# Two-layer hybrid attention, pooling, convolution and gated-merge block with adaptive modulation

A Trainium2 kernel in Tile, and a series of changes to it. Each change is traced through the code, then its result is given.

`run` walks a list of `Step` objects; the Sync queue loads each weight unit into a `raw` tile, and ScalarE and VectorE split values into F32R high and low parts with `split`. `mm3` then sums three TensorE products in a PSUM tile of tag `b`, and a step's `post` evacuates it. Almost every activation lives in one of 73 SBUF slots of tag `u`; VectorE work passed to `defer` waits in `dq` until the next `flush`. In `layer_out`, `evac` scales each of the 16 output blocks into `zg` and sums their squares in `sums["zz"]`, except that layer 1's last square is kept in `sums["last"]`; `tail0` and `tail1` turn that sum into a per-token factor and add the residual. Semaphores generated from the recorded tile accesses order the engines.

## The inputs

The reference program's inputs, by name, type and shape:

~~~text
x: float32 [1, 256, 2048]
c: float32 [1, 2048]
ctx: float32 [1, 256, 2048]
c_ctx: float32 [2048]
w_ada: float32 [2, 2048, 6144]
b_ada: float32 [2, 6144]
g_pre: float32 [2, 2048]
g_post: float32 [2, 2048]
w_in: float32 [2, 2048, 14080]
na_rpb: float32 [2, 8, 15, 31]
pool_w: float32 [2, 4, 128, 128]
pool_scale: float32 [2, 512]
q_norm: float32 [2, 64]
k_norm: float32 [2, 64]
conv_w: float32 [2, 31, 512]
conv_b: float32 [2, 512]
conv_ln_g: float32 [2, 512]
conv_ln_b: float32 [2, 512]
conv_pw: float32 [2, 512, 512]
w_branch: float32 [2, 4, 512, 2048]
w_out: float32 [2, 2048, 2048]
~~~

## The kernel

This version passes the check below. Parts that the changes do not touch are left out, as marked.

~~~python
from contextlib import ExitStack
from collections import deque
import numpy as np
import concourse.bass as bass
import concourse.tile as tile
from concourse import mybir
from concourse._compat import with_exitstack
F32 = mybir.dt.float32
F32R = mybir.dt.float32r
AF = mybir.ActivationFunctionType
ALU = mybir.AluOpType
AX = mybir.AxisListType
D = 2048
NK = 16
EPS = 1e-6
TAPS = 31
POOLS = (2, 4, 8, 16)
PARTS = (("a_k", 512), ("a_v", 512), ("c_k", 128), ("c_v", 128), ("a_q", 512), ("c_q", 512),
         ("a_gate", 512), ("b_in", 512), ("b_gate", 512), ("c_gate", 512), ("d_glu", 1024),
         ("d_gate", 512), ("merge", 8192))
OFF = {}
_o = 0
# ... lines 23 to 25 left out
KO = ([("b_in", i) for i in range(4)] + [("a_k", i) for i in range(3)],
      [("b_in", i) for i in range(4)] + [("b_gate", i) for i in range(4)])
GLU = [("d_glu", i + 4 * s) for i in range(4) for s in range(2)]
def _seq(*names):
    r = []
    for n in names:
        r += GLU if n == "d_glu" else [(n, i) for i in range(dict(PARTS)[n] // 128)]
    return r
PROJ = ([("a_k", 3)] + _seq("a_q", "a_v", "b_gate", "c_k", "c_v", "c_q", "a_gate", "c_gate",
                                       "d_glu"),
        _seq("d_glu", "a_q", "c_q", "a_k", "a_v", "c_k", "c_v", "a_gate", "c_gate"))
LATE = _seq("d_gate")
ADA_AT = ("a_gate", "c_gate", "d_glu")
CONV_AT = ((2, 2), (0, 12))
MORDER = ((1, 0, 2, 3), (1, 3, 0, 2))
BR = "abcd"
CST = {}
# ... lines 43 to 47 left out
NCST = _o
class Step:
    __slots__ = ("unit", "half", "mm", "post", "pre", "pulls", "again", "cap")
    def __init__(self, unit, half, mm, post=None, pre=None, pulls=("", ""), again=False, cap=1.9):
        self.unit, self.half, self.mm, self.post, self.pre = unit, half, mm, post, pre
        self.pulls, self.again, self.cap = pulls, again, cap
class Unit:
    def __init__(self, src, widths, raw="raw", split="w", keep=False):
        self.src, self.widths, self.keep = src, widths, keep
        self.rpool, self.spool = raw, split
        self.raw = None
        self.hi = {}
        self.lo = {}
class Kernel:
    NU = 73
    NRAW = 3
    NHI, NLO, LOOK = 4, 3, 3
    SLOW = 12
    KEPT = 14
    EARLY = (6, 14)
    def __init__(self, ctx, tc, a, out):
        self.tc, self.nc, self.a, self.out = tc, tc.nc, a, out
        nc = tc.nc
        self.V, self.S, self.T, self.G = nc.vector, nc.scalar, nc.tensor, nc.gpsimd
        pool = lambda n, b, **k: ctx.enter_context(tc.tile_pool(name=n, bufs=b, **k))
        self.cp = pool("const", 1)
        self.rp = pool("raw", self.NRAW)
        self.hp = pool("whi", self.NHI)
        self.lp = pool("wlo", self.NLO)
        self.up = pool("u", self.NU)
        self.sp = pool("small", 10)
        self.pp = pool("ps", 8, space=bass.MemoryType.PSUM)
        self.n = 0
        self.prog = []
        self.units = []
        self.side = deque()
        self.back = deque()
        self.later_q = []
        self.dq = []
    def nm(self, p):
        self.n += 1
        return f"{p}{self.n}"
    def u(self, p="u", dt=F32):
        return self.up.tile([128, 512], dt, name=self.nm(p), tag="u")
    def us(self, n, T, p="u", dt=F32):
        if T == 512:
            return [self.u(p, dt)[:, :] for _ in range(n)]
        r = []
        while len(r) < n:
            t = self.u(p, dt)
            r += [t[:, 0:256], t[:, 256:512]]
        return r[:n]
    def ps(self, p="p"):
        return self.pp.tile([128, 512], F32, name=self.nm(p), tag="b")
    def sm(self, n):
        return self.sp.tile([128, 64], F32, name=self.nm("sm"), tag="sm")[:, 0:n]
    def const(self, name, w, dt=F32):
        return self.cp.tile([128, w], dt, name=name)
    def defer(self, fn):
        self.dq.append(fn)
    def flush(self):
        q, self.dq = self.dq, []
        for fn in q:
            fn()
    def spend(self, w):
        c = w * 0.00105 + 0.2
        self.spent += c
        if self.spent + c > self.cap:
            self.spent = 0
            return True
        return False
    def split(self, hi, lo, src, lag=False):
        self.S.copy(hi, src)
        sub = lambda: self.V.tensor_tensor(lo, src, hi.bitcast(F32), ALU.subtract)
        self.defer(sub) if lag else sub()
    def mm3(self, out, wh, wl, xh, xl, first, last):
        mm = self.T.matmul
        mm(out, wh, xh, start=first, stop=False)
        mm(out, wh, xl, start=False, stop=False)
        mm(out, wl, xh, start=False, stop=last)
    def cst(self, l, name, i=0, n=1):
        o, _ = CST[name]
        return self.cs[:, l * NCST + o + i:l * NCST + o + i + n]
    def rstd(self, src, n, inv):
        V = self.V
        v, s, r, t = (self.sm(n) for _ in range(4))
        V.tensor_scalar(v, src, inv, EPS, ALU.mult, ALU.add)
        self.S.activation(s, v, AF.Sqrt)
        V.reciprocal(r, s)
        V.tensor_tensor(t, r, r, ALU.mult)
        V.tensor_tensor(t, t, v, ALU.mult)
        V.tensor_scalar(t, t, -0.5, 1.5, ALU.mult, ALU.add)
        V.tensor_tensor(r, r, t, ALU.mult)
        return r
    def tok_sums(self, acc, T, out):
        accs = acc if isinstance(acc, list) else [acc]
        for j in range(T // 128):
            for i, a in enumerate(accs):
                self.T.matmul(out[:, 2 * j:2 * j + 2], a[:, j * 128:(j + 1) * 128], self.ones[:, 0:2],
                              start=i == 0, stop=i == len(accs) - 1)
    def tok_bcast(self, r, T, out, step=2):
        for j in range(T // 128):
            self.T.matmul(out[:, j * 128:(j + 1) * 128], r[:, step * j:step * j + 1].to_broadcast([128, 128]),
                          self.ident, is_transpose=True)
    def add(self, unit, half, mm, **k):
        if unit not in self.units[-2:]:
            self.units.append(unit)
        self.prog.append(Step(unit, half, mm, **k))
    def later(self, d, fn):
        self.later_q.append([self.j + d, fn])
    def pull(self, q):
        i = 0
        while i < len(q):
            try:
                light = next(q[i])
            except StopIteration:
                del q[i]
                continue
            i += 1
            if not light:
                break
        return i > 0
# ... lines 170 to 179 left out
    def raw_dma(self, i):
        x = self.units[i]
        n = sum(x.widths)
        x.raw = self.u("raw") if x.rpool == "u" else self.rp.tile([128, 2048], F32, name=self.nm("raw"), tag="raw")
        self.nc.sync.dma_start(x.raw[:, 0:n], x.src)
    def run(self):
        self.log = []
        prog = self.prog
        left = {id(x): len(x.widths) for x in self.units}
        nd, nh, nl, busy = 3, 0, 0, 3
        post = []
        def dmas():
            nonlocal nd, busy
            while nd < len(self.units) and (self.units[nd].rpool == "u" or busy < self.NRAW):
                busy += self.units[nd].rpool != "u"
                self.raw_dma(nd)
                nd += 1
        def ahead(i, n):
            if i >= len(prog) or i > self.j + (self.LOOK if self.j > self.SLOW else 1) or prog[i].unit.raw is None:
                return False
            if prog[i].again or prog[i].unit.spool == "u":
                return True
            return len({(id(p.unit), p.half) for p in prog[self.j:i + 1] if p.unit.spool == "w"}) <= n
        def piece(i, pool, n, dt_op):
            x, h = prog[i].unit, prog[i].half
            w, o = x.widths[h], sum(x.widths[:h])
            if x.spool == "w":
                t = [pool.tile([128, 1024], F32R, name=self.nm(n), tag=n)[:, 0:w]]
            else:
                t = [self.u(n, F32R)[:, 0:512] for _ in range(w // 512)]
            w //= len(t)
            for k, d in enumerate(t):
                dt_op(d, x.raw[:, o + k * w:o + (k + 1) * w], k)
            return t
        def hi_op(i):
            x, h = prog[i].unit, prog[i].half
            if prog[i].again:
                return
            x.hi[h] = piece(i, self.hp, "wh", lambda d, r, k: self.S.copy(d, r))
# ... lines 219 to 229 left out
        self.setup()
        for self.j, st in enumerate(prog):
            self.flush()
            while ahead(nl, self.NLO) or nl <= self.j:
# ... lines 234 to 258 left out
                st.mm(hi, lo, part)
            if st.post:
                post.append(st.post)
        self.flush()
        for fn in post:
            fn()
        self.flush()
        return self.log
    def setup(self):
        nc, a, V, S = self.nc, self.a, self.V, self.S
        self.cs = self.const("cs", 2 * NCST)
        self.ct = self.const("ct", 32)
        self.ident = self.const("ident", 128)
        self.onesr = self.const("onesr", 128, F32R)
        self.ones = self.const("ones", 128)
        self.perm = self.const("perm", 128)
        self.hsum = self.const("hsum", 50, F32R)
        self.row1 = self.const("row1", 32, F32R)
        self.sx = self.const("sx", 8)
        self.ab = [self.const(f"ab{l}", 64) for l in range(2)]
        self.gg = [self.const(f"gg{l}", 32) for l in range(2)]
        self.sc = self.const("sc", 32)
        self.sc4 = self.const("sc4", 64, F32R)
        self.hlf = self.const("hlf", 2 * (4 * TAPS + 8))
        nc.sync.dma_start(self.ct, a["cT"])
        self.x = []
        for k in range(NK):
            t = self.u("x")
            nc.sync.dma_start(t, a["xT"][k])
            self.x.append(t)
        for i, n in enumerate(("ident", "cst", "perm")):
            nc.sync.dma_start(self.cs if n == "cst" else getattr(self, n), a[n])
            self.raw_dma(i)
        hsum = self.u("heads")
        nc.sync.dma_start(hsum[:, 0:96], a["hsum"])
        V.memset(self.ones, 1.0)
        th = self.sm(32)
        S.activation(th, self.ct, AF.Tanh, scale=0.5)
# ... lines 297 to 300 left out
        V.tensor_tensor(s4[:, :, 1], self.sc, s4[:, :, 0].bitcast(F32), ALU.subtract)
        sq = None
        for k in range(NK):
            t = self.u("sq")
            S.activation(t, self.x[k], AF.Square)
            if k:
                V.tensor_tensor(sq, sq, t, ALU.add)
            else:
                sq = t
        st = {}
        def sums():
            p = st["p"] = self.ps()
            self.tok_sums(sq, 512, p)
        def rstd():
            V.tensor_copy(self.sx, st["p"][:, 0:8])
            st["r"] = self.rstd(self.sx, 8, 1.0 / D)
        def bcast():
            p = st["p"] = self.ps()
            self.tok_bcast(st["r"], 512, p)
        def copy():
            self.R = self.u("R")
            S.copy(self.R, st.pop("p"))
        self.j = 0
        for i, fn in zip((0, 2, 4, 5), (sums, rstd, bcast, copy)):
            self.later(i, fn)
        V.tensor_copy(self.onesr, self.ones)
        self.later(4, lambda: self.setup_consts(hsum))
    def setup_consts(self, hsum):
        V = self.V
# ... lines 330 to 335 left out
    def mod_cols(self, l, k, scale, shift):
        ab = self.ab[l].rearrange("p (k c s) -> p k c s", c=2, s=2)
        self.V.tensor_scalar(ab[:, k, 0, :], scale, self.cst(l, "b_scale", k), self.cst(l, "g_pre", k),
                             ALU.add, ALU.mult)
        self.V.tensor_scalar(ab[:, k, 1, :], shift, self.cst(l, "b_shift", k), None, ALU.add)
    def modulate(self, l, k, s, out, xn):
        ab = self.ab[l].rearrange("p (k c s) -> p k c s", c=2, s=2)
        self.S.activation(out, xn, AF.Identity, scale=ab[:, k, 0, s:s + 1], bias=ab[:, k, 1, s:s + 1])
    def startup(self):
        V, S, T = self.V, self.S, self.T
        self.hh, self.hl = [None] * NK, [None] * NK
        def build(k):
            xn = self.x[k]
            for s in range(2):
                self.modulate(0, k, s, xn[:, s * 256:(s + 1) * 256], xn[:, s * 256:(s + 1) * 256])
            hi, lo = self.u("hh", F32R), self.u("hl", F32R)
            self.split(hi, lo, xn, lag=True)
            self.hh[k], self.hl[k] = [hi[:, :]], [lo[:, :]]
            self.x[k] = None
        pa = {}
        def ada(g, q, half):
            def mm(hi, lo, i):
                if q == 0 and half == 0 and i == 0:
                    pa[g] = self.ps("pa")
                rb = 4 * q + 2 * half + i
                w = self.sc4[:, 4 * rb:4 * rb + 4]
                T.matmul(pa[g][0:4, :], w, hi[i], start=rb == 0, stop=False)
                T.matmul(pa[g][0:4, :], w, lo[i], start=False, stop=rb == 15)
            return mm
        def ada_post(g):
            def post():
                row = self.u("row")
                S.copy(row[0:4, :], pa.pop(g)[0:4, :])
                def cols():
                    pc = self.ps()
                    for j in range(4):
                        T.matmul(pc[:, 4 * j:4 * j + 4], row[0:4, j * 128:(j + 1) * 128], self.ident[0:4, 0:4],
                                 is_transpose=True)
                    for i in range(2):
                        V.tensor_tensor(self.x[2 * g + i], self.x[2 * g + i], self.R, ALU.mult)
# ... lines 376 to 388 left out
        def kout(k, h):
            def mm(hi, lo, part):
                for c in (((0, 1), (2, 3)), ((4, 5), (6,)))[h][part]:
                    if k == 0:
                        pk[c] = self.ps("pk")
                    s = slice((c - 4 * h) * 128, (c - 4 * h + 1) * 128)
                    self.mm3(pk[c], hi[:, s], lo[:, s], self.hh[k][0], self.hl[k][0], k == 0, k == 15)
            return mm
        def kpost():
            for c, (n, i) in enumerate(KO[0]):
                self.store(0, n, i, pk[c])
            self.side.append(self.pool_task(0))
        def add_ada(g, q):
            x = Unit(self.a["ada0"][4 * g + q], [1024, 1024], split="u")
            for half in range(2):
                last = q == 3 and half == 1
                self.add(x, half, ada(g, q, half), post=ada_post(g) if last else None)
        def add_k():
            for k in range(NK):
                for h in range(2):
                    x = Unit(self.a[f"wk0{h}"][k], [512 - 128 * h], raw="u")
                    self.add(x, 0, kout(k, h), post=kpost if k == 15 and h else None)
                    yield
# ... lines 412 to 419 left out
    def store(self, l, n, i, p):
        V, S = self.V, self.S
        L = self.L
        T = L["T"] if n not in ("a_k", "a_v", "c_k", "c_v") else 512
# ... lines 424 to 428 left out
            def gate():
                V.scalar_tensor_tensor(t, t, 1.0, p, ALU.add, ALU.mult)
                L["gate"][b, i] = t
                self.try_gate(b, i)
# ... lines 433 to 446 left out
    def slot(self, key, i, T, dt=F32):
        L = self.L
# ... lines 449 to 454 left out
    def try_gate(self, b, i):
        L = self.L
        if (b, i) in L["gate"] and (b, i) in L["outr"] and (b, i) not in L["done"]:
            t = L["gate"].pop((b, i))
            o = L["outr"][b, i]
            self.V.scalar_tensor_tensor(o, t, 0.5, o, ALU.mult, ALU.mult)
            L["done"].add((b, i))
    def out_ready(self, b, i, o):
        self.L["outr"][b, i] = o
        self.try_gate(b, i)
    def proj_mm(self, box, xh, xl, T, half, nk=8):
        def mm(hi, lo, part):
            if half == 0 and part == 0:
                box.append(self.ps("pm"))
            XH, XL = xh(), xl()
# ... lines 470 to 482 left out
    def pool_task(self, l):
        L, V, S, T = self.L, self.V, self.S, self.T
        W = L["T"]
# ... lines 486 to 495 left out
        def tick():
            for q in fins:
                if q:
                    q.popleft()()
        def finish(g, acc):
            d = {}
            def parts():
                d["h"], d["l"] = self.us(1, W, "dh", F32R)[0], self.us(1, W, "dl", F32R)[0]
                self.split(d["h"], d["l"], acc, lag=True)
            def mm():
                d["p"] = self.ps()[:, 0:W]
                s = slice(g * 128, (g + 1) * 128)
                self.mm3(d["p"], ph[:, s], pl[:, s], d["h"], d["l"], True, True)
            def evac():
                o = self.slot("ob", g, W)
                S.activation(o, d.pop("p"), AF.Copy, scale=self.cst(l, "pool_scale", g))
                self.defer(lambda: self.out_ready("b", g, o))
# ... lines 513 to 541 left out
    def conv_task(self, l):
        L, V, S, T = self.L, self.V, self.S, self.T
        W = L["T"]
# ... lines 545 to 606 left out
        for i in range(7):
            if i < 4:
                V.tensor_tensor(accs[i], accs[i], p, ALU.mult)
            if 0 <= i - 2 < 4:
                a = accs[i - 2]
                V.tensor_scalar(a, a, self.cst(l, "ln_g", i - 2), self.cst(l, "ln_b", i - 2), ALU.mult, ALU.add)
                V.scalar_tensor_tensor(a, th[i - 2], 1.0, a, ALU.add, ALU.mult)
                th[i - 2] = None
            if 0 <= i - 3 < 4:
                self.split(sh[i - 3], sl[i - 3], accs[i - 3], lag=True)
                accs[i - 3] = None
            if 0 <= i - 1 < 4:
                c = i - 1
                th[c] = self.us(1, W, "th")[0]
                S.activation(th[c], accs[c], AF.Tanh, scale=hlf[:, 124 + c:125 + c], bias=hlf[:, 128 + c:129 + c])
            yield
        L["conv"] = sh, sl
        self.hold = False
    def conv_pw(self, l):
        x = Unit(self.a["convpw"][l], [1024, 1024])
        def mm(half):
            def f(hi, lo, part):
                L = self.L
                W = L["T"]
# ... lines 631 to 639 left out
        def post(half):
            def f():
                L = self.L
# ... lines 643 to 651 left out
    def attn(self, units):
        n = len(units)
        at = lambda i: units[i] if 0 <= i < n else None
        units[0]["prep"][0]()
# ... lines 656 to 682 left out
                self.att_tr(y, 1)
            if x:
                self.att_norm(x)
            yield
    def att_s(self, x):
        q, kd, kl = (x["pair"][n][x["row"] // 64] for n in ("q", "kd", "kl"))
        if x["lat"]:
            ss = [self.ps("s")[:, :] for _ in range(2)]
        else:
            p = self.ps("s")
            ss = [p[:, 0:256], p[:, 256:512]]
        q0, k0 = (0, 0) if x["lat"] else (256, 256)
        for t in range(2):
            c = slice(q0 + t * 128, q0 + (t + 1) * 128)
            self.T.matmul(ss[t], q[:, c], kd[:, k0:512], start=True, stop=False)
            self.T.matmul(ss[t], q[:, c], kl[:, k0:512], start=False, stop=True)
        x["ss"] = ss
    def stack(self, src, w):
        r = self.us(2, w, "qs", F32R)
        for h, t in enumerate(r):
            a, b = slice(64 * h, 64 * h + 64), slice(64 - 64 * h, 128 - 64 * h)
            self.S.copy(t[a], src[a])
            self.defer(lambda t=t, a=a, b=b: self.V.tensor_tensor(t[b], src[a], t[a].bitcast(F32), ALU.subtract))
        return r
    def double(self, src):
        kd, kl = [self.u("kd", F32R) for _ in range(2)], [self.u("kl", F32R) for _ in range(2)]
        for h in range(2):
            a, b = slice(64 * h, 64 * h + 64), slice(64 - 64 * h, 128 - 64 * h)
            for o in (a, b):
                self.S.copy(kd[h][o], src[a])
            def low(t=kd[h], a=a, b=b, d=kl[h]):
                for o in (a, b):
                    self.V.tensor_tensor(d[o], src[a], t[a].bitcast(F32), ALU.subtract)
            self.defer(low)
        return kd, kl
    def vstack(self, p3, h):
        t = self.u("vs", F32R)
        t3 = t.rearrange("p (t f) -> p t f", t=4)
        self.split(t3[:, :, 0:64], t3[:, :, 64:128], p3[:, :, h * 64:(h + 1) * 64], lag=True)
        return [t[:, k * 128:(k + 1) * 128] for k in range(4)]
    def att_soft(self, x):
        V, S = self.V, self.S
# ... lines 725 to 727 left out
        P = x["P"] = self.us(2, 512 if x["lat"] else 256, "P")
# ... lines 729 to 735 left out
    def att_norm(self, x):
        st, P = x.pop("st"), x["P"]
        self.V.reciprocal(st[:, 6:8], st[:, 4:6])
        for t in range(2):
            self.S.activation(P[t], P[t], AF.Copy, scale=st[:, 6 + t:7 + t])
    def att_tr(self, x, c):
        o = 256 * c if x["lat"] else 0
        p = x["pt", c] = self.ps("pt")
        for k in range(2):
            for t in range(2):
                self.T.matmul(p[:, k * 256 + t * 128:k * 256 + t * 128 + 128],
                              x["P"][t][:, o + k * 128:o + (k + 1) * 128], self.ident, is_transpose=True)
        if c:
            del x["P"]
    def att_ev(self, x, c):
        x["th", c], x["tl", c] = self.u("th", F32R), self.u("tl", F32R)
        self.split(x["th", c], x["tl", c], x.pop(("pt", c)), lag=True)
# ... lines 753 to 762 left out
    def att_out(self, x):
# ... lines 764 to 766 left out
        L = self.L
# ... lines 768 to 771 left out
        o = 0 if x["lat"] else 256
        t = self.us(1, 256, "oo")[0]
        self.S.copy(t[0:64, :], p[64:128, :])
        def add():
            self.V.tensor_tensor(L[key][r, o:o + 256], p[0:64, :], t[0:64, :], ALU.add)
            L["cnt", b, i] += 1
            if L["cnt", b, i] == 2 * L["T"] // 256:
                self.out_ready(b, i, L.pop(key))
        self.defer(add)
    def load_bias(self, l, h):
        t = self.u("bias")
        self.nc.sync.dma_start(t, self.a["bias"][l, h])
        return t
    def units_a(self, l):
        L = self.L
        W = L["T"]
# ... lines 788 to 804 left out
    def tok_major(self, v):
        p = self.ps("vt")
        for t in range(4):
            s = slice(t * 128, (t + 1) * 128)
            self.T.matmul(p[:, s], v[:, s], self.ident, is_transpose=True)
        return p
    def attn_a(self, l):
        yield from self.attn(self.units_a(l))
    def attn_c(self, l):
        L, V, S, T = self.L, self.V, self.S, self.T
        W = L["T"]
# ... lines 816 to 825 left out
        def square(i):
            t = self.us(1, wd[i], "sq")[0]
            S.activation(t, src[i], AF.Square)
            sq[i] = self.us(1, wd[i], "sqh", F32R)[0], self.us(1, wd[i], "sql", F32R)[0]
            self.split(*sq[i], t, lag=True)
        def sums(i):
            for e, t in enumerate(sq.pop(i)):
                T.matmul(ss[0:10, 0:wd[i]], self.hsum[:, 10 * i:10 * i + 10], t, start=i == 0 and e == 0,
                         stop=i == 4 and e == 1)
# ... lines 835 to 862 left out
        def expand(i):
            p = pe[i] = self.ps("pe")[:, 0:wd[i]]
            e = hexp[i // 3][0:10, (i % 3) * 128:(i % 3 + 1) * 128]
            T.matmul(p, e, rh[:, 0:wd[i]], start=True, stop=False)
            T.matmul(p, e, rl[:, 0:wd[i]], start=False, stop=True)
        def norm(i):
            V.scalar_tensor_tensor(src[i], src[i], gs[i], pe.pop(i), ALU.mult, ALU.mult)
        def turn(i):
            p = pr[i] = self.ps("pr")[:, 0:256]
            T.matmul(p, self.perm, src[i][:, 0:256], start=True, stop=True)
        def rope(i):
            t = src[i][:, 0:256]
            z = self.us(1, 256, "rz")[0]
            V.tensor_tensor(z, pr.pop(i), tab[:, 256:512], ALU.mult)
            V.tensor_tensor(t, t, tab[:, 0:256], ALU.mult)
            V.tensor_tensor(t, t, z, ALU.add)
# ... lines 879 to 895 left out
            def prep(q=q, pair=pair):
                pair["q"] = self.stack(src[q], W)
                src[q] = None
# ... lines 899 to 904 left out
    def ada_task(self, kind):
        V, T = self.V, self.T
# ... lines 907 to 909 left out
        def load():
            if todo and todo[0][0] == g:
                rb = todo.pop(0)[1]
                t = self.u("aw")
                self.nc.sync.dma_start(t, self.a["adaD"][g0 + g, rb])
                q.append(t)
        rows = None
        fin = deque()
        def finish(g, accs):
            parts = []
            def hi():
                for a in accs:
                    parts.append((self.u("ah", F32R), self.u("al", F32R)))
                    self.split(*parts[-1], a, lag=True)
            def sums():
                nonlocal rows
                if rows is None:
# ... lines 927 to 982 left out
    def layer_proj(self, l, parts):
        rate = self.rate
        for n, i in parts:
# ... lines 986 to 992 left out
            T = 512 if kv or l == 0 else 256
# ... lines 994 to 997 left out
            def pre():
                self.need(lambda: self.ctx_ready, "ctx 1")
            def post(n=n, i=i, box=box):
                self.store(l, n, i, box.pop())
                if (n, i) == (("c_q", 3) if l == 0 else ("c_v", 0)):
                    self.side.append(self.attn_c(l))
                if (n, i) == ("d_glu", 7):
                    self.side.append(self.conv_task(l))
# ... lines 1006 to 1011 left out
    def values(self, l, g):
        x = Unit(self.a["wv"][4 * l + g], [1024, 1024])
        def mm(half):
            def f(hi, lo, part):
                L = self.L
# ... lines 1017 to 1020 left out
                for t in range(4):
                    n = self.hh[k][0].shape[-1] // 128
                    c = slice(t % n * 128, t % n * 128 + 128)
                    self.mm3(L["pv"][t], self.hh[k][t // n][:, c], self.hl[k][t // n][:, c], hi[:, w], lo[:, w],
                             k == 0, k == NK - 1)
            return f
        def post():
            L = self.L
            vs = L["a_v"] = []
            for t, p in enumerate(L.pop("pv")):
                vs.append([self.u("vs", F32R) for _ in range(2)])
                p3 = p.rearrange("p (h f) -> p h f", h=8)
                for e, v in enumerate(vs[t]):
                    v3 = v.rearrange("p (h f) -> p h f", h=4)
                    self.split(v3[:, :, 0:64], v3[:, :, 64:128], p3[:, 4 * e:4 * e + 4, :], lag=True)
# ... lines 1036 to 1038 left out
    def layer_merge(self, l):
        T = 512 if l == 0 else 256
        V, S = self.V, self.S
        xh, xl = (lambda: [t[0:1] for t in self.hh]), (lambda: [t[0:1] for t in self.hl])
        y = self.y[l] = [None] * NK
        self.yh, self.yl = [None] * NK, [None] * NK
        for bi, b in enumerate(MORDER[l]):
            o = {}
            if b == 3:
                self.layer_proj(l, LATE)
            def begin(b=b, o=o):
                L = self.L
# ... lines 1051 to 1059 left out
            def branch(f0, o=o, bp=bp):
                def mm(hi, lo, c):
                    p = self.ps("pb")[:, 0:T]
                    for k in range(4):
                        s = slice((c * 4 + k) * 128, (c * 4 + k + 1) * 128)
                        self.mm3(p, hi[:, s], lo[:, s], o["h"][k], o["l"][k], k == 0, k == 3)
                    bp[f0 + c] = p
                return mm
            def evac(f, box, bp=bp, bi=bi):
                p = box.pop()[:, 0:T]
                t = self.us(1, T, "mt")[0]
                S.activation(t, p, AF.Tanh, scale=0.5)
                def fin(q=bp.pop(f)):
# ... lines 1073 to 1076 left out
                    else:
                        V.scalar_tensor_tensor(y[f], t, 0.5, y[f], ALU.mult, ALU.add)
                    if bi == 3 and f < self.EARLY[l]:
                        self.defer(lambda: self.ysplit(l, f))
                self.defer(fin)
            for f in range(NK):
                if (bi, f) == CONV_AT[l]:
                    self.conv_pw(l)
# ... lines 1085 to 1096 left out
    def ysplit(self, l, k):
        T = 512 if l == 0 else 256
        self.yh[k], self.yl[k] = self.slot("yh", k, T, F32R), self.slot("yl", k, T, F32R)
        self.split(self.yh[k], self.yl[k], self.y[l][k], lag=True)
        self.y[l][k] = None
    def layer_out(self, l):
        T = 512 if l == 0 else 256
        S = self.S
        zg = self.zg[l] = [[None] * (NK // 2) for _ in range(2)]
        def begin():
            self.hh = self.hl = None
            self.sums = {}
            self.flush()
            for k in range(NK):
                if self.y[l][k] is not None:
                    self.ysplit(l, k)
            self.need(lambda: f"g{l}" in self.ada_done, f"gate {l}")
            if l == 0:
                self.xr = {}
                for g in range(2):
                    self.load_x(g, 0)
        def evac(f, box, streams):
            p = box.pop()
            if f == 12:
                t = self.sm(1)
                S.activation(t, self.ones[:, 0:1], AF.Sqrt)
            gg = self.gg[l].rearrange("p (f s) -> p f s", s=2)
            n = 256 * len(streams)
            h = slice(f % 2 * 256, f % 2 * 256 + 256)
            sq = self.us(1, n, "sq")[0]
            S.activation(sq, p[:, 0:n], AF.Square)
            if l and f == NK - 1:
                self.sums["last"] = sq
            else:
                self.sum_up("zz", 256 * streams[0], sq)
            for i, s in enumerate(streams):
                if zg[s][f // 2] is None:
                    zg[s][f // 2] = self.u("zg")
                S.activation(zg[s][f // 2][:, h], p[:, i * 256:i * 256 + 256], AF.Copy, scale=gg[:, f, s:s + 1])
            if l == 0 and 0 in streams:
                t = self.u("xz")
                S.activation(t[:, 256:512], p[:, 0:256], AF.Square, scale=gg[:, f, 0:1])
                x = self.xr[f // 2, 0]
                if f % 2:
                    del self.xr[f // 2, 0]
                    if f < NK - 4:
                        self.load_x(f // 2 + 2, 0)
                def prod():
                    self.V.tensor_tensor(t[:, 0:256], zg[0][f // 2][:, h], x[:, h], ALU.mult)
                    self.sum_up("xz", 0, t)
                self.defer(prod)
            if f == NK - 1 and 0 in streams:
                self.flush()
                (self.tail0 if l == 0 else self.tail1)()
        def steps(x, f, streams, again):
            box = []
            if len(streams) == T // 256:
                yh, yl = (lambda: [[t] for t in self.yh]), (lambda: [[t] for t in self.yl])
            else:
                c = slice(streams[0] * 256, streams[0] * 256 + 256)
                yh, yl = (lambda: [[t[:, c]] for t in self.yh]), (lambda: [[t[:, c]] for t in self.yl])
            for half in range(2):
                self.add(x, half, self.proj_mm(box, yh, yl, T, half), again=again,
                         pre=begin if f == 0 and half == 0 else None,
                         post=(lambda: evac(f, box, streams)) if half else None,
                         pulls=("s", "s") if again else ("", "b") if l == 0 else ("", ""))
        kept = {}
        for f in range(NK):
            keep = l == 0 and f >= self.KEPT
            x = Unit(self.a["wm"][self.wi], [1024, 1024], keep=keep, split="w" if f == NK - 1 or not keep else "u")
            self.wi += 1
            steps(x, f, [0] if keep else list(range(T // 256)), False)
            if keep:
                kept[f] = x
        for f in kept:
            steps(kept[f], f, [1], True)
    def load_x(self, g, s):
        t = self.xr[g, s] = self.u("xr")
        self.nc.sync.dma_start(t.rearrange("p (i t) -> p i t", i=2),
                               self.a["xT"][2 * g:2 * g + 2, :, s * 256:s * 256 + 256].rearrange("i p t -> p i t"))
    def sum_up(self, key, o, t):
        n = t.shape[-1]
        if key in self.sums:
            a = self.sums[key][:, o:o + n]
            self.defer(lambda: self.V.tensor_tensor(a, a, t, ALU.add))
        else:
            self.sums[key] = t
    def tail0(self):
        V, S = self.V, self.S
        self.new_layer(1)
        zg, sums, G = self.zg[0], self.sums, NK // 2
        self.x1 = [None] * G
        self.hh, self.hl = [[] for _ in range(NK)], [[] for _ in range(NK)]
        two = lambda t: t.rearrange("p (i t) -> p i t", i=2)
        both = lambda r: r.unsqueeze(1).to_broadcast([128, 2, 256])
        def residual(s, g, R):
            x, z = self.u("x1"), zg[s][g]
            V.tensor_tensor(two(z), two(z), both(R), ALU.mult)
            V.tensor_tensor(x, self.xr.pop((g, s)), z, ALU.add)
            return x
        xn = {}
        def scale(s, g, x, R2):
            t = xn[s, g] = self.u("xn")
            V.tensor_tensor(two(t), two(x), both(R2), ALU.mult)
        def build(s, g):
            t = xn.pop((s, g))
            for i in range(2):
                c = t[:, i * 256:i * 256 + 256]
                self.modulate(1, 2 * g + i, s, c, c)
            hi, lo = self.u("hh", F32R), self.u("hl", F32R)
            self.split(hi, lo, t, lag=True)
            for i in range(2):
                self.hh[2 * g + i].append(hi[:, i * 256:i * 256 + 256])
                self.hl[2 * g + i].append(lo[:, i * 256:i * 256 + 256])
        def lat_task():
# ... lines 1212 to 1216 left out
            p = self.ps()
            self.tok_sums(sums["zz"], 256, p)
            self.tok_sums(sums["xz"], 512, p[:, 4:12])
            r = self.rstd(p[:, 0:4], 4, 1.0 / D)
            t = self.sm(4)
# ... lines 1222 to 1233 left out
            def scale1(g):
                self.x1[g] = residual(0, g, R)
                scale(0, g, self.x1[g], R2)
                if g < G - 3:
                    self.load_x(g + 3, 0)
# ... lines 1239 to 1246 left out
        def ctx_task():
            for g in range(2):
                self.load_x(g, 1)
            p = self.ps()
            self.tok_sums(sums["zz"][:, 256:512], 256, p)
            yield
            r = self.rstd(p[:, 0:4], 4, 1.0 / D)
            yield
            yield
            R = self.u("R")[:, 0:256]
# ... lines 1257 to 1259 left out
            yield
            xs, sq = [], []
            for g in range(G + 2):
                if g < G:
# ... lines 1264 to 1266 left out
                if 0 < g <= G:
                    sq.append(self.u("sq"))
                    S.activation(sq[-1], xs[g - 1], AF.Square)
                if g > 2:
                    V.tensor_tensor(sq[0], sq[0], sq.pop(1), ALU.add)
                yield
            yield
            p = self.ps()
            self.tok_sums(sq[0], 512, p)
            yield
            t = self.sm(4)
# ... lines 1278 to 1299 left out
    def start1(self):
# ... lines 1301 to 1311 left out
        def post():
            for c, (n, i) in enumerate(KO[1]):
                self.store(1, n, i, pk[c // 2][:, (c % 2) * 256:(c % 2) * 256 + 256])
            self.side.append(self.pool_task(1))
        def pre(k):
            if k == 0:
                self.need(lambda: self.lat_ready, "lat 1")
                self.side.append(self.ctx_task())
            if k < 12:
                (self.build1 if k % 2 else self.scale1)(k // 2 + 2)
        for g in range(8):
            x = Unit(self.a["wk1"][g], [1024, 1024])
            for half in range(2):
                k = 2 * g + half
                self.add(x, half, kout(k), pre=lambda k=k: pre(k), post=post if k == 15 else None, pulls=("", ""))
    def tail1(self):
        V = self.V
        p = self.ps()
        self.tok_sums([self.sums["zz"], self.sums["last"]], 256, p)
        r = self.rstd(p[:, 0:4], 4, 1.0 / D)
        p = self.ps()
        self.tok_bcast(r, 256, p)
        R = p[:, 0:256].unsqueeze(1).to_broadcast([128, 2, 256])
        for g in range(NK // 2):
            z = self.zg[1][0][g]
            z3 = z.rearrange("p (i t) -> p i t", i=2)
            V.tensor_tensor(z3, z3, R, ALU.mult)
            V.tensor_tensor(z, self.x1[g], z, ALU.add)
            self.nc.sync.dma_start(self.out[g * 256:(g + 1) * 256, :].rearrange("(i p) t -> p i t", p=128), z3)
    def new_layer(self, l):
        self.L = dict(T=512 if l == 0 else 256, gate={}, outr={}, done=set())
    def build(self):
        self.rate = {(0, "p"): ("s", "s"), (0, "kv"): ("s", "s"), (1, "p"): ("s", ""), (1, "kv"): ("s", "s")}
        for bi in range(4):
            self.rate[0, "m", bi] = ("s", "s") if bi == 0 else ("s", "b")
            self.rate[1, "m", bi] = ("s", "") if bi < 2 else ("s", "b")
        self.wi = self.bi = 0
        self.ada_done = set()
        self.hold = self.busy = False
        self.y, self.zg = {}, {}
        self.new_layer(0)
        self.startup()
        self.layer_proj(0, PROJ[0])
        for n in ("g0", "ss1", "g1"):
            self.back.append(self.ada_task(n))
        self.layer_merge(0)
        self.layer_out(0)
        self.start1()
        self.layer_proj(1, PROJ[1])
        self.layer_merge(1)
        self.layer_out(1)
        return self.run()
@with_exitstack
def hybrid_kernel(ctx, tc, a, out):
    k = Kernel(ctx, tc, a, out)
    with tc.manual_schedule():
        return k.build()
def _tiles(w, cols):
    r = w.shape[0] // 128
    return np.stack([w[:, c:c + 128].reshape(r, 128, 128).transpose(1, 0, 2).reshape(128, r * 128) for c in cols])
def _cols(v):
    return v.reshape(-1, 128).T
def layout(inp):
# ... lines 1375 to 1377 left out
    xx = np.concatenate([inp["x"][0], inp["ctx"][0]], 0)
    a["xT"] = xx.T.reshape(NK, 128, 512)
    a["cT"] = np.stack([_cols(inp["c"][0]), _cols(inp["c_ctx"])], 2).reshape(128, 32)
    cst = []
    for l in range(2):
        sh, sc, ga = np.split(inp["b_ada"][l], 3)
        cw = inp["conv_w"][l].reshape(TAPS, 4, 128).transpose(2, 1, 0).reshape(128, 4 * TAPS)
        cst += [_cols(sc), _cols(sh), _cols(ga), _cols(inp["g_pre"][l]), _cols(inp["g_post"][l]),
                _cols(inp["pool_scale"][l]), cw, _cols(inp["conv_b"][l]), _cols(inp["conv_ln_g"][l]),
                _cols(inp["conv_ln_b"][l]), np.tile(inp["q_norm"][l], 2)[:, None],
                np.tile(inp["k_norm"][l], 2)[:, None]]
    a["cst"] = np.concatenate(cst, 1)
    def ada_cols(l, cols):
        w = np.concatenate([w_ada[l][:, c:c + 128] for c in cols], 1)
        return w.reshape(NK, 128, 512)
    pair = lambda g: [D + 256 * g, 256 * g, D + 256 * g + 128, 256 * g + 128]
    gate = lambda g: [2 * D + 512 * g + 128 * i for i in range(4)]
# ... lines 1395 to 1399 left out
    w0, w1 = (np.concatenate([w_in[l][:, col(n, i):col(n, i) + 128] for n, i in KO[l]], 1) for l in range(2))
    w0 = w0.reshape(NK, 128, 896)
    a["wk00"], a["wk01"] = w0[:, :, 0:512], w0[:, :, 512:896]
    a["wk1"] = w1.reshape(8, 2, 128, 1024).transpose(0, 2, 1, 3).reshape(8, 128, 2048)
    wm, wb = [], []
    for l in range(2):
        wm.append(_tiles(w_in[l], [col(n, i) for n, i in PROJ[l] if n != "a_v"]))
        for bi, b in enumerate(MORDER[l]):
            if b == 3:
                wm.append(_tiles(w_in[l], [col(n, i) for n, i in LATE]))
            wm.append(_tiles(w_in[l], [OFF["merge"] + b * D + 128 * f for f in range(NK)]))
            t = _tiles(w_br[l, b], [128 * f for f in range(NK)])
            wb.append(t.reshape(8, 2, 128, 512).transpose(0, 2, 1, 3).reshape(8, 128, 1024))
        wm.append(_tiles(w_out[l], [128 * f for f in range(NK)]))
    a["wm"] = np.concatenate(wm)
    a["wv"] = np.concatenate([w_in[l][:, OFF["a_v"]:OFF["a_v"] + 512].reshape(4, 4, 128, 512).transpose(0, 2, 1, 3)
# ... lines 1416 to 1427 left out
    a["bias"] = b.reshape(2, 8, 2, 128, 256).transpose(0, 1, 3, 2, 4).reshape(2, 8, 128, 512)
    a["ident"] = np.eye(128, dtype=f32)
    perm = np.zeros((128, 128), f32)
    for m in range(128):
# ... lines 1432 to 1453 left out
    for ksz in POOLS:
        lo = np.clip(t - ksz // 2, 0, 255)
        hi = np.clip(t + ksz - 1 - ksz // 2, 0, 255)
        inv.append(np.tile((f32(1) / (hi - lo + 1).astype(f32))[None, :], (128, 1)))
    a["invc"] = np.stack([np.concatenate(inv[0:2], 1), np.concatenate(inv[2:4], 1)])
    return {n: np.ascontiguousarray(v) for n, v in a.items()}
def kernel(**inputs):
# ... lines 1461 to 1465 left out
    for n, v in arrays.items():
        feed[f"in_{n}_dram"] = v
        args[n] = nc.dram_tensor(f"in_{n}_dram", v.shape, mybir.dt.from_np(v.dtype), kind="ExternalInput").ap()
    out = nc.dram_tensor("out_0_dram", (D, 256), F32, kind="ExternalOutput").ap()
# ... lines 1470 to 1474 left out
~~~

## The check

Each version is built for the chip and then run in the instruction-level simulator with its race detector on. The run must end, and the outputs must be finite and agree with the reference within bounds. A version can fail by a data race (a PSUM bank conflict among them), a semaphore race, a deadlock, NaN or inf, wrong values, a read of memory that it has not written, or a refusal by the build. The simulator fills memory that was never written with NaN and refuses most reads of bytes that still belong to an earlier tile. Tile gives a tile its slot at its first write; tiles of one tag take their slots in the order in which the code first writes them, while other ready work may be reordered; a deadlock over slots is found when the kernel is built.

## Change 1, to the kernel above

~~~diff
--- before.py
+++ after.py
@@ -140,11 +140,9 @@
         V.tensor_tensor(r, r, t, ALU.mult)
         return r
     def tok_sums(self, acc, T, out):
-        accs = acc if isinstance(acc, list) else [acc]
         for j in range(T // 128):
-            for i, a in enumerate(accs):
-                self.T.matmul(out[:, 2 * j:2 * j + 2], a[:, j * 128:(j + 1) * 128], self.ones[:, 0:2],
-                              start=i == 0, stop=i == len(accs) - 1)
+            self.T.matmul(out[:, 2 * j:2 * j + 2], acc[:, j * 128:(j + 1) * 128], self.ones[:, 0:2],
+                          start=True, stop=True)
     def tok_bcast(self, r, T, out, step=2):
         for j in range(T // 128):
             self.T.matmul(out[:, j * 128:(j + 1) * 128], r[:, step * j:step * j + 1].to_broadcast([128, 128]),
@@ -1133,6 +1131,9 @@
                 if zg[s][f // 2] is None:
                     zg[s][f // 2] = self.u("zg")
                 S.activation(zg[s][f // 2][:, h], p[:, i * 256:i * 256 + 256], AF.Copy, scale=gg[:, f, s:s + 1])
+            sq = self.us(1, n, "sq")[0]
+            S.activation(sq, p[:, 0:n], AF.Square)
+            self.sum_up("zz", 256 * streams[0], sq)
             if l == 0 and 0 in streams:
                 t = self.u("xz")
                 S.activation(t[:, 256:512], p[:, 0:256], AF.Square, scale=gg[:, f, 0:1])
@@ -1327,17 +1328,17 @@
     def tail1(self):
         V = self.V
         p = self.ps()
-        self.tok_sums([self.sums["zz"], self.sums["last"]], 256, p)
+        self.tok_sums(self.sums["zz"], 256, p)
         r = self.rstd(p[:, 0:4], 4, 1.0 / D)
         p = self.ps()
         self.tok_bcast(r, 256, p)
         R = p[:, 0:256].unsqueeze(1).to_broadcast([128, 2, 256])
-        for g in range(NK // 2):
-            z = self.zg[1][0][g]
+        for f in range(0, NK, 2):
+            z = self.zg[1][0][f // 2]
             z3 = z.rearrange("p (i t) -> p i t", i=2)
             V.tensor_tensor(z3, z3, R, ALU.mult)
-            V.tensor_tensor(z, self.x1[g], z, ALU.add)
-            self.nc.sync.dma_start(self.out[g * 256:(g + 1) * 256, :].rearrange("(i p) t -> p i t", p=128), z3)
+            V.tensor_tensor(z, self.x1[f // 2], z, ALU.add)
+            self.nc.sync.dma_start(self.out[f * 128:(f + 2) * 128, :].rearrange("(i p) t -> p i t", p=128), z3)
     def new_layer(self, l):
         self.L = dict(T=512 if l == 0 else 256, gate={}, outr={}, done=set())
     def build(self):
~~~

The change reduces `tok_sums` to one accumulator, adds a square-and-`sum_up` block after the `zg` copies in `evac` beside the existing one, and has `tail1` read `sums["zz"]` alone. Two things are to be checked: whether every output block's square enters `sums["zz"]` exactly once in both layers, and whether the last block's deferred add is issued before `tok_sums` reads `sums["zz"]` in `tail1`.

In `evac` the old block still writes `sq` and, for every block except layer 1's last, calls `self.sum_up("zz", 256 * streams[0], sq)`. After the `zg` copies a second `sq` squares the same `p[:, 0:n]` and calls `sum_up` with no condition. In layer 0 each of the 16 blocks enters `sums["zz"]` twice. In layer 1 blocks 0 to 14 enter twice, while block 15 goes once to `sums["last"]` and once to `sums["zz"]`: 31 squares where 16 belong.

The order at the end is right. For `f == NK - 1`, `evac` calls `self.flush()` before `tail1`, so the pending adds are issued ahead of the matmuls of `tok_sums`, which wait for them.

The sum that is read is too large, and `rstd(p[:, 0:4], 4, 1.0 / D)` still divides by 2048. With equal blocks the mean square is 31/16 of the true one, and the factor is sqrt(16/31), or 0.72 of it. `tail1` multiplies every `z3` by that factor, so the normalized term of each output is over a quarter short, and the values are wrong.

Verdict: it gives wrong values.

Result: the version gave wrong values.

~~~text
output 0 (1, 256, 2048): relative error 2.393e-01 (under 2e-2 is asked for); farthest at (0, 148, 1993): -1.066038966178894 for -4.377763271331787
~~~

## Change 2, to the kernel above

~~~diff
--- before.py
+++ after.py
@@ -1123,16 +1123,13 @@
             gg = self.gg[l].rearrange("p (f s) -> p f s", s=2)
             n = 256 * len(streams)
             h = slice(f % 2 * 256, f % 2 * 256 + 256)
-            sq = self.us(1, n, "sq")[0]
-            S.activation(sq, p[:, 0:n], AF.Square)
-            if l and f == NK - 1:
-                self.sums["last"] = sq
-            else:
-                self.sum_up("zz", 256 * streams[0], sq)
             for i, s in enumerate(streams):
                 if zg[s][f // 2] is None:
                     zg[s][f // 2] = self.u("zg")
                 S.activation(zg[s][f // 2][:, h], p[:, i * 256:i * 256 + 256], AF.Copy, scale=gg[:, f, s:s + 1])
+            sq = self.us(1, n, "sq")[0]
+            S.activation(sq, p[:, 0:n], AF.Square)
+            self.sum_up("zz", 256 * streams[0], sq)
             if l == 0 and 0 in streams:
                 t = self.u("xz")
                 S.activation(t[:, 256:512], p[:, 0:256], AF.Square, scale=gg[:, f, 0:1])
@@ -1327,17 +1324,17 @@
     def tail1(self):
         V = self.V
         p = self.ps()
-        self.tok_sums([self.sums["zz"], self.sums["last"]], 256, p)
+        self.tok_sums(self.sums["zz"], 256, p)
         r = self.rstd(p[:, 0:4], 4, 1.0 / D)
         p = self.ps()
         self.tok_bcast(r, 256, p)
         R = p[:, 0:256].unsqueeze(1).to_broadcast([128, 2, 256])
-        for g in range(NK // 2):
-            z = self.zg[1][0][g]
+        for f in range(0, NK, 2):
+            z = self.zg[1][0][f // 2]
             z3 = z.rearrange("p (i t) -> p i t", i=2)
             V.tensor_tensor(z3, z3, R, ALU.mult)
-            V.tensor_tensor(z, self.x1[g], z, ALU.add)
-            self.nc.sync.dma_start(self.out[g * 256:(g + 1) * 256, :].rearrange("(i p) t -> p i t", p=128), z3)
+            V.tensor_tensor(z, self.x1[f // 2], z, ALU.add)
+            self.nc.sync.dma_start(self.out[f * 128:(f + 2) * 128, :].rearrange("(i p) t -> p i t", p=128), z3)
     def new_layer(self, l):
         self.L = dict(T=512 if l == 0 else 256, gate={}, outr={}, done=set())
     def build(self):
~~~

The change moves the square in `evac` after the `zg` copies, adds every block's square into `sums["zz"]`, drops `sums["last"]`, and rewrites the loop of `tail1` to step `f` by two. Two things are to be checked: whether the add for block `NK - 1` is issued before `tail1` reads `sums["zz"]`, and whether the new first-write order of `zg`, `sq` and `xz` lets every `u` slot be released.

For block 15 of layer 1, `sum_up` finds the key that block 0 set and puts its add on `dq`. The same call of `evac` then reaches `if f == NK - 1 and 0 in streams:`, whose `self.flush()` runs everything on `dq` before `tail1` is called. The add is issued before the matmuls of `tok_sums`, and their recorded read of `sums["zz"]` makes them wait for it. One square is stored and 15 are added.

An even layer 0 block with two streams takes one `u` slot for `sq`, two for `zg` and one for `xz`. The order `sq`, `zg`, `zg`, `xz` becomes `zg`, `zg`, `sq`, `xz`. None of the four has its last use in this stretch: deferred adds read `sq` and `xz`, and the tail reads `zg`. The same four tiles are live at its end, so the peak against 73 slots is unchanged. Layer 1's last `sq` is now released by its add.

The loop of `tail1` visits `f // 2` from 0 to 7, and `f * 128:(f + 2) * 128` names the same 256 rows.

Verdict: it passes the check.

Result: the version passed the check.

## Change 3, on top of change 2

~~~diff
--- before.py
+++ after.py
@@ -1123,13 +1123,16 @@
             gg = self.gg[l].rearrange("p (f s) -> p f s", s=2)
             n = 256 * len(streams)
             h = slice(f % 2 * 256, f % 2 * 256 + 256)
+            sq = self.us(1, n, "sq")[0]
+            S.activation(sq, p[:, 0:n], AF.Square)
+            if l and f == NK - 1:
+                self.sums["last"] = sq
+            else:
+                self.sum_up("zz", 256 * streams[0], sq)
             for i, s in enumerate(streams):
                 if zg[s][f // 2] is None:
                     zg[s][f // 2] = self.u("zg")
                 S.activation(zg[s][f // 2][:, h], p[:, i * 256:i * 256 + 256], AF.Copy, scale=gg[:, f, s:s + 1])
-            sq = self.us(1, n, "sq")[0]
-            S.activation(sq, p[:, 0:n], AF.Square)
-            self.sum_up("zz", 256 * streams[0], sq)
             if l == 0 and 0 in streams:
                 t = self.u("xz")
                 S.activation(t[:, 256:512], p[:, 0:256], AF.Square, scale=gg[:, f, 0:1])
@@ -1324,7 +1327,7 @@
     def tail1(self):
         V = self.V
         p = self.ps()
-        self.tok_sums(self.sums["zz"], 256, p)
+        self.tok_sums([self.sums["zz"], self.sums["last"]], 256, p)
         r = self.rstd(p[:, 0:4], 4, 1.0 / D)
         p = self.ps()
         self.tok_bcast(r, 256, p)
~~~

The change moves the square in `evac` back before the `zg` copies, keeps layer 1's last square in `sums["last"]`, and has `tail1` pass both tiles to `tok_sums`. Two things are to be checked: whether `tok_sums` accumulates the two tiles into each column pair of `out` without disturbing another pair, and whether `sums["zz"]` and `sums["last"]` together hold every square once when `tail1` reads them.

For `T` of 256, `tok_sums` issues four matmuls: two on `out[:, 0:2]`, then two on `out[:, 2:4]`. In each pair the first has `start` true, and the second has it false and adds. The Trainium skill's page "PSUM — Partial Sum Buffer" states that such a start clears the written-bits of the whole 2 KiB bank in the quadrants written, but not the data. The start of the second pair clears the bits of columns 0 and 1 after both of their matmuls, and nothing adds there again. Its own second matmul finds the bits that its first has just set.

In layer 1, block 0 is stored as `sums["zz"]`, blocks 1 to 14 are added, and block 15 is `sums["last"]`: 1 + 14 + 1 squares, each once. `self.flush()` in `evac` issues any pending add before `tail1`, and the matmuls wait for the writers of both tiles. In layer 0 `if l and f == NK - 1:` is false, so all blocks enter `sums["zz"]`, and the `isinstance` test wraps a single tile.

With `sq` ahead of `zg`, the tiles live once the square and the copies are done are the same set, and `tail1` takes no `u` tile before its matmuls release `sums["last"]`.

Verdict: it passes the check.

Result: the version passed the check.

## Change 4, to the kernel above

~~~diff
--- before.py
+++ after.py
@@ -148,7 +148,7 @@
     def tok_bcast(self, r, T, out, step=2):
         for j in range(T // 128):
             self.T.matmul(out[:, j * 128:(j + 1) * 128], r[:, step * j:step * j + 1].to_broadcast([128, 128]),
-                          self.ident, is_transpose=True)
+                          self.ident, start=True, stop=True)
     def add(self, unit, half, mm, **k):
         if unit not in self.units[-2:]:
             self.units.append(unit)
@@ -274,6 +274,7 @@
         self.perm = self.const("perm", 128)
         self.hsum = self.const("hsum", 50, F32R)
         self.row1 = self.const("row1", 32, F32R)
+        self.sel4 = self.const("sel4", 2)
         self.sx = self.const("sx", 8)
         self.ab = [self.const(f"ab{l}", 64) for l in range(2)]
         self.gg = [self.const(f"gg{l}", 32) for l in range(2)]
~~~

The change makes `tok_bcast` an ordinary matmul against `self.ident` with `start=True, stop=True` in place of a transpose, and declares a constant tile `sel4`. Two things are to be checked: whether each matmul yields its tokens' `r` values on all partitions while the slices of `out` written earlier keep their data, and whether `sel4`, which the shown code neither writes nor reads, is accepted by the build.

The stationary operand is `r[:, step * j:step * j + 1].to_broadcast([128, 128])`, so its row k holds `r` of token k in every column; the moving operand is `self.ident`. The Trainium skill's page "TensorE: Matmul & The Clock Gate" gives a matmul as `lhsT.T @ rhs`. Element (m, n) is the sum over k of r[k] times ident[k, n], which is r[n] on every partition m. In `rstd`, `EPS` keeps `v` positive, so the `r` it returns is finite and the other 127 products are zeros.

A slice is 128 fp32 columns, 512 bytes; four fill one 2 KiB bank. By the Trainium skill's page "PSUM — Partial Sum Buffer", a start clears written-bits over the bank and keeps the data. `tok_bcast` writes each slice with a single matmul and adds to none, so the earlier slices stay intact.

`sel4` is a [128, 2] tile of the `const` pool. No printed line of the kernel names it, and the diff adds only the declaration. A tile takes its slot at its first write, and this one has none; with no read either, no unwritten byte reaches a result.

Verdict: it passes the check.

Result: the version passed the check.
